# A change to a kernel

A Trainium2 kernel in Tile. Each change is traced through the code before it is run; then its result is given, and at the end why.

## The reference

~~~python
import jax, jax.numpy as jnp
from jax import lax
import numpy as np
D_MODEL = 1024
BATCH = 1
SEQ = 1024
DEPTH = 1
CHUNK = 64
N_META = 16
Q_BLOCK = 128
EPS = 1e-6
ROPE_THETA = 10000.0
CONV_W = 256
CONV_K = 3
MLA_HEADS = 8
QK_NOPE = 64
QK_ROPE = 32
QK_HEAD = QK_NOPE + QK_ROPE
V_HEAD = 64
MLA_W = MLA_HEADS * V_HEAD
Q_RANK = 256
KV_RANK = 128
RET_HEADS = 4
RET_HEAD = 64
RET_W = RET_HEADS * RET_HEAD
D_MIX = CONV_W + MLA_W + RET_W
IN_SPLITS = (CONV_W, CONV_W, CONV_W, CONV_W, Q_RANK, KV_RANK, QK_ROPE, MLA_W, RET_W, RET_W, RET_W, RET_W)
D_IN = int(np.sum(IN_SPLITS))
IN_OFFSETS = tuple(int(o) for o in np.cumsum(IN_SPLITS)[:-1])
kernel_name = "hybrid_conv_mla_retention_trunk"
def rms_norm(x, w):
    xf = x.astype(jnp.float32)
    y = xf * lax.rsqrt(jnp.mean(xf * xf, axis=-1, keepdims=True) + EPS)
    return (y * w.astype(jnp.float32)).astype(x.dtype)
def rope_tables(n_pos, dim, dtype):
    inv = 1.0 / (ROPE_THETA ** (jnp.arange(0, dim, 2, dtype=jnp.float32) / dim))
    ang = jnp.arange(n_pos, dtype=jnp.float32)[:, None] * inv[None, :]
    return jnp.cos(ang).astype(dtype), jnp.sin(ang).astype(dtype)
def apply_rope(x, cos, sin):
    x1, x2 = jnp.split(x, 2, axis=-1)
    c = cos[:, None, :]
    s = sin[:, None, :]
    return jnp.concatenate([x1 * c - x2 * s, x1 * s + x2 * c], axis=-1)
def chunk_ids(n):
    pos = jnp.arange(n)
    return jnp.where(pos < N_META, 0, 1 + (pos - N_META) // CHUNK)
def short_conv_mixer(xin, b, c, z, conv_w, conv_b):
    L = xin.shape[1]
    u = jnp.pad(c * xin, ((0, 0), (CONV_K - 1, 0), (0, 0)))
    y = conv_b
    for j in range(CONV_K):
        y = y + u[:, j:j + L] * conv_w[j]
    return b * y * jax.nn.silu(z)
def mla_mixer(c_q, c_kv, k_rope, z, q_a_norm, w_uq, kv_a_norm, w_ukv, q_norm, k_norm, cos, sin):
    B, L, _ = c_q.shape
    q = (rms_norm(c_q, q_a_norm) @ w_uq).reshape(B, L, MLA_HEADS, QK_HEAD)
    kv = (rms_norm(c_kv, kv_a_norm) @ w_ukv).reshape(B, L, MLA_HEADS, QK_NOPE + V_HEAD)
    k_nope, v = kv[..., :QK_NOPE], kv[..., QK_NOPE:]
    k_r = jnp.broadcast_to(k_rope[:, :, None, :], (B, L, MLA_HEADS, QK_ROPE))
    k = jnp.concatenate([k_nope, k_r], axis=-1)
    q = rms_norm(q, q_norm)
    k = rms_norm(k, k_norm)
    q = jnp.concatenate([q[..., :QK_NOPE], apply_rope(q[..., QK_NOPE:], cos, sin)], axis=-1)
    k = jnp.concatenate([k[..., :QK_NOPE], apply_rope(k[..., QK_NOPE:], cos, sin)], axis=-1)
    Lp = -(-L // Q_BLOCK) * Q_BLOCK
    pad = ((0, 0), (0, Lp - L), (0, 0), (0, 0))
    q = jnp.pad(q, pad)
    k = jnp.pad(k, pad)
    v = jnp.pad(v, pad)
    cid = chunk_ids(Lp)
    n_blk = Lp // Q_BLOCK
    q_blocks = q.reshape(B, n_blk, Q_BLOCK, MLA_HEADS, QK_HEAD).transpose(1, 0, 2, 3, 4)
    cid_blocks = cid.reshape(n_blk, Q_BLOCK)
    scale = QK_HEAD ** -0.5
    neg = jnp.finfo(jnp.float32).min
    def attend(args):
        qb, qc = args
        s = jnp.einsum('bqhd,bkhd->bhqk', qb, k).astype(jnp.float32) * scale
        mask = cid[None, :] <= qc[:, None]
        s = jnp.where(mask[None, None], s, neg)
        p = jax.nn.softmax(s, axis=-1).astype(v.dtype)
        return jnp.einsum('bhqk,bkhd->bqhd', p, v)
    o = lax.map(attend, (q_blocks, cid_blocks))
    o = o.transpose(1, 0, 2, 3, 4).reshape(B, Lp, MLA_W)[:, :L]
    return o * jax.nn.silu(z)
def retention_mixer(q, k, v, z, ret_norm, cos, sin):
    B, L, _ = q.shape
    dt = q.dtype
    q = apply_rope(q.reshape(B, L, RET_HEADS, RET_HEAD), cos, sin)
    k = apply_rope(k.reshape(B, L, RET_HEADS, RET_HEAD), cos, sin) * (RET_HEAD ** -0.5)
    v = v.reshape(B, L, RET_HEADS, RET_HEAD)
    front = CHUNK - N_META
    back = (-(front + L)) % CHUNK
    pad = ((0, 0), (front, back), (0, 0), (0, 0))
    n_chk = (front + L + back) // CHUNK
    qc = jnp.pad(q, pad).reshape(B, n_chk, CHUNK, RET_HEADS, RET_HEAD)
    kc = jnp.pad(k, pad).reshape(B, n_chk, CHUNK, RET_HEADS, RET_HEAD)
    vc = jnp.pad(v, pad).reshape(B, n_chk, CHUNK, RET_HEADS, RET_HEAD)
    log_g = jnp.log1p(-jnp.exp2(-5.0 - jnp.arange(RET_HEADS, dtype=jnp.float32)))
    idx = jnp.arange(CHUNK, dtype=jnp.float32)
    intra_decay = jnp.exp(log_g[:, None, None] * jnp.abs(idx[:, None] - idx[None, :])).astype(dt)
    kv_decay = jnp.exp(log_g[:, None] * (CHUNK - 1.0 - idx)[None, :]).astype(dt)
    q_decay = jnp.exp(log_g[:, None] * (idx + 1.0)[None, :]).astype(dt)
    chunk_decay = jnp.exp(log_g * CHUNK).astype(dt)
    s = jnp.einsum('bnchd,bnmhd->bnhcm', qc, kc) * intra_decay
    o_intra = jnp.einsum('bnhcm,bnmhd->bnchd', s, vc)
    kv = jnp.einsum('bnmhd,hm,bnmhe->nbhde', kc, kv_decay, vc)
    def step(state, kv_n):
        return state * chunk_decay[None, :, None, None] + kv_n, state
    _, prev = lax.scan(step, jnp.zeros_like(kv[0]), kv)
    o_cross = jnp.einsum('bnchd,nbhde->bnche', qc, prev) * q_decay.T[None, None, :, :, None]
    o = (o_intra + o_cross).reshape(B, n_chk * CHUNK, RET_HEADS, RET_HEAD)[:, front:front + L]
    o = rms_norm(o, ret_norm).reshape(B, L, RET_W)
    return o * jax.nn.silu(z)
def setup_inputs(seed: int = 0) -> dict:
    key = jax.random.key(seed)
    ks = jax.random.split(key, 16)
    f32 = jnp.float32
    def nrm(k, shape, scale):
        return jax.random.normal(k, shape, f32) * scale
    def gain(k, shape):
        return 1.0 + 0.05 * jax.random.normal(k, shape, f32)
    return {
        "x": jax.random.normal(ks[0], (BATCH, SEQ, D_MODEL), f32),
        "meta_tokens": nrm(ks[1], (N_META, D_MODEL), 1.0),
        "ln_w": gain(ks[2], (DEPTH, D_MODEL)),
        "w_in": nrm(ks[3], (DEPTH, D_MODEL, D_IN), D_MODEL ** -0.5),
        "w_out": nrm(ks[4], (DEPTH, D_MIX, D_MODEL), D_MIX ** -0.5),
        "conv_w": nrm(ks[5], (DEPTH, CONV_K, CONV_W), CONV_K ** -0.5),
        "conv_b": nrm(ks[6], (DEPTH, CONV_W), 0.02),
        "q_a_norm": gain(ks[7], (DEPTH, Q_RANK)),
        "w_uq": nrm(ks[8], (DEPTH, Q_RANK, MLA_HEADS * QK_HEAD), Q_RANK ** -0.5),
        "kv_a_norm": gain(ks[9], (DEPTH, KV_RANK)),
        "w_ukv": nrm(ks[10], (DEPTH, KV_RANK, MLA_HEADS * (QK_NOPE + V_HEAD)), KV_RANK ** -0.5),
        "q_norm": gain(ks[11], (DEPTH, QK_HEAD)),
        "k_norm": gain(ks[12], (DEPTH, QK_HEAD)),
        "ret_norm": gain(ks[13], (DEPTH, RET_HEAD)),
    }
def reference(x, meta_tokens, ln_w, w_in, w_out, conv_w, conv_b, q_a_norm, w_uq, kv_a_norm, w_ukv,
              q_norm, k_norm, ret_norm):
    B = x.shape[0]
    meta = jnp.broadcast_to(meta_tokens[None].astype(x.dtype), (B, N_META, D_MODEL))
    h = jnp.concatenate([meta, x], axis=1)
    L = h.shape[1]
    cos_m, sin_m = rope_tables(L, QK_ROPE, h.dtype)
    cos_r, sin_r = rope_tables(L, RET_HEAD, h.dtype)
    for l in range(DEPTH):
        u = rms_norm(h, ln_w[l])
        (cx, cb, cc, cz, cq, ckv, krope, mz, rq, rk, rv, rz) = jnp.split(u @ w_in[l], IN_OFFSETS, axis=-1)
        y_conv = short_conv_mixer(cx, cb, cc, cz, conv_w[l], conv_b[l])
        y_mla = mla_mixer(cq, ckv, krope, mz, q_a_norm[l], w_uq[l], kv_a_norm[l], w_ukv[l],
                          q_norm[l], k_norm[l], cos_m, sin_m)
        y_ret = retention_mixer(rq, rk, rv, rz, ret_norm[l], cos_r, sin_r)
        y = jnp.concatenate([y_conv, y_mla, y_ret], axis=-1)
        h = h + y @ w_out[l]
    return h[:, N_META:]
_drawn_inputs = setup_inputs
def setup_inputs(seed=0):
    import zlib
    import numpy as np
    out = dict(_drawn_inputs(seed))
    spreads = {}
    factors = {'conv_b': 33.472,
     'q_a_norm': 8.0,
     'kv_a_norm': 8.0,
     'q_norm': 8.0,
     'k_norm': 8.0,
     'ret_norm': 13.873}
    for name, (base, spread) in spreads.items():
        noise = np.random.default_rng([zlib.crc32(name.encode()), seed]).standard_normal(out[name].shape)
        drawn = base * np.exp(spread * noise) if base else spread * noise
        out[name] = __import__('jax').numpy.asarray(drawn.astype(out[name].dtype))
    for name, factor in factors.items():
        out[name] = (out[name] * factor).astype(out[name].dtype)
    return out
~~~

## The kernel

This version passes the check below. Parts that the changes do not touch are left out, as marked.

~~~python
import math
import concourse.bass as bass
import concourse.tile as tile
from concourse import mybir
from concourse.masks import make_identity
F32 = mybir.dt.float32
F32R = mybir.dt.float32r
BF16 = mybir.dt.bfloat16
AF = mybir.ActivationFunctionType
ALU = mybir.AluOpType
AX = mybir.AxisListType
P = 128
D = 1024
KT = D // P
NM = 16
SEQ = 1024
NT = SEQ // P
L = NM + SEQ
H = 8
EPS = 1e-6
BIG = 2.0 ** 100
UNITS = ["mz", "A", "r0", "r1", "c0", "c1"]
UCOLS = {"mz": 512, "A": 416, "r0": 512, "r1": 512, "c0": 512, "c1": 512}
UOFF = {}
# ... lines 25 to 28 left out
WTOT = _o
V_LN, V_QA, V_KVA, V_QN, V_KN, V_CW, V_CB, V_RN = 0, 8, 10, 11, 12, 13, 19, 21
NV = 22
C_TA = 0
C_TB = C_TA + 9 * 32
C_RA = C_TB + 9 * 32
C_RB = C_RA + 9 * 64
C_DT = C_RB + 9 * 64
C_EQ = C_DT + 4 * P
C_KD = C_EQ + 4
C_KM = C_KD + 4
C_G = C_KM + 4
NC_ = C_G + 2
def trunk(tc, ins, outs):
    from contextlib import ExitStack
    nc = tc.nc
    PSUM = bass.MemoryType.PSUM
# ... lines 46 to 48 left out
    def pool(name, bufs=1, **kw):
        st = ExitStack()
        p = st.enter_context(tc.tile_pool(name=name, bufs=bufs, reuse_waits="tile", **kw))
        return p, st.close
    top = ExitStack()
    NA, NW, GA = 4, 11, 0
    cp = top.enter_context(tc.tile_pool(name="cp", bufs=1))
    wp = top.enter_context(tc.tile_pool(name="wp", bufs=12))
    wsp = top.enter_context(tc.tile_pool(name="wsp", bufs=3))
    hp_pool = top.enter_context(tc.tile_pool(name="hpp", bufs=2))
    dp = top.enter_context(tc.tile_pool(name="dp", bufs=1, space=bass.MemoryType.DRAM))
    vxe = cp.tile([P, 3, 9], F32, name="vxe")
    q_s = dp.tile([NT, P, 768], F32, name="q_s")
    k_s = dp.tile([NT, P, 768], F32, name="k_s")
    v_s = dp.tile([L, 512], F32, name="v_s")
    mz_s = dp.tile([4, P, SEQ], F32, name="mz_s")
    y_s = dp.tile([4, P, SEQ], F32, name="y_s")
    p_s = dp.tile([2, SEQ, 512], F32, name="p_s")
    vec = cp.tile([P, NV], F32, name="vec")
    wrow = cp.tile([P, 128], F32, name="wrow")
    ident = cp.tile([P, P], F32, name="ident")
    make_identity(nc, ident)
    acts = cp.tile([P, 1], F32, name="acts")
    half_neg = cp.tile([P, 16], F32, name="half_neg")
    nc.gpsimd.memset(half_neg, -0.5)
    ones = cp.tile([P, P], F32, name="ones")
    nc.gpsimd.memset(ones, 1.0)
    vx = cp.tile([P, 9], F32, name="vx")
    r = cp.tile([P, 9], F32, name="r")
    kmh = cp.tile([96, H, NM], F32R, name="kmh")
    kml = cp.tile([96, H, NM], F32R, name="kml")
    wqk = cp.tile([P, 1], F32, name="wqk")
    def rsqrt(out, in_, n, rows=P):
        nc.gpsimd.tensor_tensor(out, in_, half_neg[:rows, :n], op=ALU.pow)
    def split(hi, lo, src, scale=None, lo_eng=None):
        if scale is None:
            nc.scalar.copy(hi, src)
            (lo_eng or nc.vector).tensor_tensor(lo, src, hi.bitcast(F32), op=ALU.subtract)
        else:
            nc.scalar.activation(hi, src, AF.Copy, scale=scale)
            nc.vector.scalar_tensor_tensor(lo, src, scale, hi.bitcast(F32), op0=ALU.mult, op1=ALU.subtract)
    def mm3(out, l_, r_, first, last):
        for i, (x_, y_) in enumerate(((l_[0], r_[0]), (l_[0], r_[1]), (l_[1], r_[0]))):
            nc.tensor.matmul(out, lhsT=x_, rhs=y_, start=first and i == 0, stop=last and i == 2)
    def load_w(u, k, eng=None, between=None):
        n = UCOLS[u]
        st = wsp.tile([P, 512], F32, tag="ws", name=f"ws_{u}{k}")
        o = UOFF[u] + k * n
        (eng or nc.sync).dma_start(st[:, :n], win_d[:, o:o + n])
        if between:
            between()
        hi = wp.tile([P, 512], F32R, tag="wh", name=f"wh_{u}{k}")
        lo = wp.tile([P, 512], F32R, tag="wl", name=f"wl_{u}{k}")
        split(hi[:, :n], lo[:, :n], st[:, :n], lo_eng=nc.gpsimd if k % 3 == 2 else nc.vector)
        return hi, lo
    def tok(t):
        return (0, NM) if t == 8 else (NM + t * P, P)
    pend, now, born = [], [0], [0]
    def later(fn):
        pend.append((born[0], fn))
    def step():
        now[0] += 1
        due = sorted(pend, key=lambda e: e[0])
        pend.clear()
        for born[0], fn in due:
            fn()
        born[0] = now[0]
# ... lines 116 to 118 left out
    conp, close_con = pool("conp", side="right")
    con = conp.tile([P, NC_], F32, name="con")
    tabs = conp.tile([P, 4, 9, 32], F32, name="tabs")
    xap, close_xa = pool("xap", side="right")
    HA = NM + SEQ // 2
    XA, XB = [], []
    def X(k, lo_, n):
        src, o = (XA, lo_) if lo_ < HA else (XB, lo_ - HA)
        return [x[:, o:o + n] for x in src[k]]
    def work(tag, name, dtype=F32):
        if tag in ("t0", "t1", "t2"):
            return wkc.tile([P, 512], dtype, tag=tag, name=name, bufs=2 if tag == "t1" else 3)
        return wka.tile([P, 512], dtype, tag=tag, name=name)
    def hk(name):
        return hp_pool.tile([P, 1536], F32, tag="k", name=name)
    rb = xbp.tile([P, L], F32, name="rb")
    with tc.tile_pool(name="ps0", bufs=1, space=PSUM, reuse_waits="tile") as ps0:
        warm = work("t3", "warm")[:, :256]
        nc.vector.memset(warm, 0.0)
        warm2 = ps0.tile([P, 512], F32, tag="rps", name="warm2", bufs=2)
# ... lines 139 to 141 left out
        def rest(b, g, a, ks=range(KT)):
            for k in ks:
                mm3(a, [w[:, b * P:b * P + P] for w in wmz[k]], X(k, NM + g * 512, 512), k == 0, k == KT - 1)
        accs = {bg: ps0.tile([P, 512], F32, name=f"mz{bg[0]}{bg[1]}") for bg in ((2, 1), (2, 0), (1, 1), (1, 0), (0, 1), (0, 0))}
        wmz = []
        for k in range(KT):
            st = hp_pool.tile([P, 1536], F32, tag="kq"[k % 2], name=f"xs{k}")
# ... lines 149 to 157 left out
            def split_x(src, p, o, n, c):
                x = [p.tile([P, n], F32R, name=f"x{c}{i}{k}") for i in "hl"]
                split(x[0], x[1], st[:, o:o + n], scale=ln)
                src.append(x)
            def first():
                nc.sync.dma_start(st[:, HA:], xT_d[:, NV + HA:NV + L])
                split_x(XA, xap, 0, HA, "a")
# ... lines 165 to 174 left out
        ssh = cp.tile([P, 2, 9], F32, name="ssh")
        nc.gpsimd.memset(ssh, float(D // 2))
        for g, ts_ in enumerate(((0, 1, 2, 3), (4, 5, 6, 7), (8,))):
# ... lines 178 to 196 left out
        def r_row(g):
            dg = work("t2", f"dg{g}").rearrange("p (t q) -> p t q", t=4)
            rps = ps0.tile([P, 512], F32, tag="rps", name=f"rps{g}", bufs=2)
            nc.vector.tensor_tensor(dg, ident[:, None, :].to_broadcast([P, 4, P]),
                                    r[:, 4 * g:4 * g + 4, None].to_broadcast([P, 4, P]), op=ALU.mult)
            nc.tensor.matmul(rps, lhsT=ones, rhs=dg.rearrange("p t q -> p (t q)"), start=True, stop=True)
            nc.vector.tensor_copy(rb[:, NM + g * 512:NM + g * 512 + 512], rps)
# ... lines 204 to 209 left out
        for g in range(2):
            accs[3, g] = ps0.tile([P, 512], F32, tag="rps", name=f"mz3{g}", bufs=2)
# ... lines 212 to 226 left out
    def pst(tag, name):
        return (psj if tag == "pj" else psw).tile([P, 512], F32, tag=tag, name=name)
# ... lines 229 to 231 left out
    uq = [hp_pool.tile([P, 2, 768], F32R, tag="q", name=f"uq{i}") for i in range(2)]
    uk = [hp_pool.tile([P, 2, 512], F32R, tag="v", name=f"uk{i}") for i in range(2)]
    for i, (src, u_, j, sc) in enumerate([(wuq_d[:, 0, :], uq, 0, V_QA), (wuq_d[:, 1, :], uq, 1, V_QA + 1),
                                          (wukv_d[:, :512], uk, 0, V_KVA), (wukv_d[:, 512:], uk, 1, V_KVA)]):
        n = src.shape[-1]
        st = wka.tile([P, 768], F32, tag="sq", name=f"ust{i}", bufs=1)
# ... lines 238 to 245 left out
    def small(tag, name, n):
        return wka.tile([P, n], F32, tag=tag, name=name)
    def a_proj(t):
        t0, rows = tok(t)
        c0 = 0 if t != 8 else 256
        ps = pst("pj", f"A{t}")
        for k in range(KT):
            mm3(ps[:rows, c0:416], X(k, t0, rows), [w[:, c0:416] for w in wA[k]], k == 0, k == KT - 1)
        later(lambda: a_lat(t, ps))
    def a_lat(t, ps):
        _, rows = tok(t)
        R = slice(0, rows)
        isq = t != 8
        c0 = 0 if isq else 256
# ... lines 260 to 262 left out
        b0 = c0 // P
# ... lines 264 to 284 left out
    def a_up(t, ckv, ct, ss, m, kro):
        _, rows = tok(t)
        R = slice(0, rows)
# ... lines 288 to 319 left out
        sq = wka.tile([P, 768], F32, tag="sq", name=f"qsq{t}", bufs=1)
        for j in range(2):
            nc.scalar.copy(qo[:, 4 * j:4 * j + 4], qps[j][:, :384].rearrange("p (h d) -> p h d", h=4))
        qr = wka.tile([P, 2, H, 32], F32, tag="qr", name=f"qr{t}", bufs=1)
# ... lines 324 to 337 left out
    def a_meta(ko):
        kp = pst("a", "kmp")
        for h in range(H):
            nc.tensor.transpose(out=kp[:96, h * NM:h * NM + NM], in_=ko[:NM, h], identity=ident[:NM, :NM])
        split(kmh, kml, kp[:96, :H * NM].rearrange("p (h m) -> p h m", h=H))
    def r_meta():
        dg = work("t2", "dg2")
        rps = pst("a", "rps2")
        nc.vector.tensor_scalar(dg[:NM, :NM], ident[:NM, :NM], r[:NM, 8:9], None, op0=ALU.mult)
        nc.tensor.matmul(rps[:, :NM], lhsT=ones[:NM], rhs=dg[:NM, :NM], start=True, stop=True)
        nc.vector.tensor_copy(rb[:, :NM], rps[:, :NM])
    for t in [8] + list(range(NT)):
# ... lines 350 to 353 left out
        if t == 3:
            wr = [[load_w("r0", k) for k in range(KT)]]
    rA = con[:, C_RA:C_RB].rearrange("p (t d) -> p t d", t=9)
    rB = con[:, C_RB:C_DT].rearrange("p (t d) -> p t d", t=9)
    DT = con[:, C_DT:C_EQ].rearrange("p (h c) -> p h c", h=4)
    state = [cp.tile([P, P], F32, name=f"state{u}") for u in range(2)]
    for u in range(2):
        nc.gpsimd.memset(state[u], 0.0)
    oz = {}
    def r_proj(u, t):
        t0, rows = tok(t)
        cs = slice(0, 512) if t != 8 else slice(128, 384)
        ps = pst("pj", f"r{u}_{t}")
        for k in range(KT):
            mm3(ps[:rows, cs], X(k, t0, rows), [w[:, cs] for w in wr[u][k]], k == 0, k == KT - 1)
        later(lambda: r_rope(u, t, ps))
    def r_rope(u, t, ps):
        _, rows = tok(t)
        R = slice(0, rows)
        isq = t != 8
        cs = slice(0, 512) if isq else slice(128, 384)
        rtf = work("t0", f"rt{u}_{t}")
        rt = rtf.rearrange("p (a d) -> p a d", a=8)
# ... lines 377 to 386 left out
        kw = wka.tile([P, 2, 64], F32, tag="kw", name=f"kw{u}_{t}")
        kd0 = (C_KD if isq else C_KM) + 2 * u
        for j in range(2):
            nc.gpsimd.tensor_scalar(kw[R, j], qk[R, 2 + j], con[R, kd0 + j:kd0 + j + 1], 1.0, op0=ALU.mult, op1=ALU.mult)
        qs = None
        if isq:
            tp = pst("a", f"rtp{u}_{t}")
            for j in range(2):
                nc.tensor.transpose(out=tp[:, j * P:j * P + P], in_=qk[:, 2 * j:2 * j + 2], identity=ident)
            qs = work("t2", f"qs{u}_{t}").rearrange("p (a q) -> p a q", a=4)
            nc.scalar.copy(qs[:, :2], tp[:, :256].rearrange("p (a q) -> p a q", a=2))
            if t % 4 == 0:
                oz[u, t // 4] = (work("t3", f"osb{u}_{t}"), work("t4", f"zsb{u}_{t}"))
            zs = oz[u, t // 4][1].rearrange("p (t d) -> p t d", t=4)[:, t % 4]
            nc.scalar.activation(zs, rtf[:, 384:], AF.Tanh, scale=0.5)
            nc.vector.scalar_tensor_tensor(zs, zs, 1.0, rtf[:, 384:], op0=ALU.add, op1=ALU.mult)
        later(lambda: r_score(u, t, rt, qs, kw))
    def r_score(u, t, rt, qs, kw):
        _, rows = tok(t)
        R = slice(0, rows)
        stt = state[u]
        if t != 8:
            sp = [pst("b", f"rsp{u}_{t}_{j}") for j in range(2)]
            for j in range(2):
                js = slice(64 * j, 64 * j + 64)
                nc.tensor.matmul(sp[j][:, :P], lhsT=qs[js, 1], rhs=qs[js, 0], start=True, stop=True)
                nc.vector.tensor_tensor(qs[:, 2 + j], sp[j][:, :P], DT[:, 2 * u + j], op=ALU.mult)
            op = pst("c", f"rop{u}_{t}")
            nc.tensor.matmul(op[:, :P], lhsT=qs[:, 0], rhs=stt, start=True, stop=False)
            later(lambda: r_out(u, t, rt, qs, op))
        if t != NT - 1:
            up = pst("a", f"rup{u}_{t}")
            for j in range(2):
                nc.tensor.matmul(up[64 * j:64 * j + 64, :64], lhsT=kw[R, j], rhs=rt[R, 4 + j], start=True, stop=True)
            for j in range(2):
                js = slice(64 * j, 64 * j + 64)
                nc.vector.scalar_tensor_tensor(stt[js, js], stt[js, js], con[js, C_G + u:C_G + u + 1], up[js, :64],
                                               op0=ALU.mult, op1=ALU.add)
    def r_out(u, t, rt, qs, op):
        for j in range(2):
            nc.tensor.matmul(op[:, 64 * j:64 * j + 64], lhsT=qs[:, 2 + j], rhs=rt[:, 4 + j], start=False, stop=j == 1)
        osb, zsb = oz[u, t // 4]
        nc.scalar.copy(osb[:, (t % 4) * P:(t % 4) * P + P], op[:, :P])
        if t % 4 == 3:
            r_norm(u, t, osb, zsb)
    def r_norm(u, t, osb, zsb):
# ... lines 433 to 437 left out
        so = wka.tile([P, 4, 2], F32, tag="so", name=f"so{u}_{t}")
# ... lines 439 to 445 left out
        def fin():
            yp = pst("a", f"yp{u}_{t}")
            for j in range(4):
                nc.tensor.transpose(out=yp[:, j * P:j * P + P], in_=yr[:, j * P:j * P + P], identity=ident)
            nc.scalar.copy(yt, yp)
            g = t // 4
            nc.sync.dma_start(y_s[2 + u][:, g * 512:g * 512 + 512], yt)
# ... lines 453 to 462 left out
    def feat(u, b, lo_, n, name):
        pp = pst("pj", name)
        for k in range(KT):
            mm3(pp[:, :n], [w[:, b * P:b * P + P] for w in wc[u][k]], X(k, lo_, n), k == 0, k == KT - 1)
        step()
        return pp
    def load_pair(hp):
        qt = hp_pool.tile([P, NT, 192], F32, tag="q", name=f"q{hp}")
        kt = hp_pool.tile([P, NT, 192], F32, tag="k", name=f"k{hp}")
        vt = hp_pool.tile([P, NT, 128], F32, tag="v", name=f"v{hp}")
        nc.sync.dma_start(kt, k_s.rearrange("t p c -> p t c")[:, :, hp * 192:hp * 192 + 192])
        nc.sync.dma_start(qt, q_s.rearrange("t p c -> p t c")[:, :, hp * 192:hp * 192 + 192])
        nc.sync.dma_start(vt, v_s[:SEQ, hp * 128:hp * 128 + 128].rearrange("(b p) c -> p b c", p=P))
        return qt, kt, vt
# ... lines 477 to 494 left out
        yv = work("t0", f"yv{u}_{g}")
# ... lines 496 to 507 left out
        nc.gpsimd.tensor_tensor(yv, yv, z, op=ALU.mult)
        nc.gpsimd.tensor_tensor(yv, yv, rg, op=ALU.mult)
        cy[u, g] = yv
    def conv_cb(u, g):
        yv = cy[u, g]
        pb = feat(u, 2, NM + g * 512, 512, f"cb{u}_{g}")
        nc.vector.tensor_tensor(yv, pb, yv, op=ALU.mult)
        nc.sync.dma_start(y_s[u][:, g * 512:g * 512 + 512], yv)
# ... lines 516 to 522 left out
    pairs = [load_pair(0)]
    def load_wo(k, g):
        wh = wp.tile([P, 512], F32R, tag="wh", name=f"woh{k}_{g}")
        wl = wp.tile([P, 512], F32R, tag="wl", name=f"wol{k}_{g}")
        st = at1.tile([P, 512], F32, tag="wst", name=f"wos{k}_{g}", bufs=4)
        nc.sync.dma_start(st, wout_d[:, k, g * 512:g * 512 + 512])
        wo[k, g] = (wh, wl)
        def cut():
            if k >= 6:
                nc.gpsimd.tensor_scalar(st, st, vec[:, V_RN:V_RN + 1], 1.0, op0=ALU.mult, op1=ALU.mult)
            split(wh, wl, st, lo_eng=nc.gpsimd)
        return cut
    wo, Y = {}, {}
    LA = 4
    FILL = [[0, 0, 1, 2, 2, 3, 3, 4], [0, 1, 3, 3, 4, 5, 6, 7]] + [[0, 1, 2, 3, 3, 5, 6, 7]] * 5 + [[0, 1, 2, 3, 5, 6, 6, 7]]
    PACE = [8 * h + t for h in range(H) for t in FILL[h]]
    QK = (3, 3, 4, 4)
    ON_DVE = ((4, 4), (5, 4), (6, 4), (7, 4))
    PM_DVE = (1, 2, 3)
# ... lines 542 to 545 left out
    LP = L + 4
    kp_, close_kp = pool("kp", side="right")
    at1, close_at1 = pool("at1", 3, side="right")
    ps1, close_ps1 = pool("ps1", space=PSUM)
    kT = [[kp_.tile([104, LP], F32R, name=f"kt{i}{s}") for s in "hl"] for i in range(2)]
    qT = [[kp_.tile([104, SEQ], F32R, name=f"qt{i}{s}") for s in "hl"] for i in range(2)]
    msk = at1.tile([P, LP], F32, tag="pr", name="msk")
    nc.sync.dma_start(msk[96:104, :SEQ], ins["qmask"])
    msk2 = at1.tile([P, LP], F32, tag="pr", name="msk2")
    nc.sync.dma_start(msk2[96:104], ins["kmask"])
    for i in range(2):
        nc.vector.tensor_copy(qT[i][0][96:104], msk[96:104, :SEQ])
        nc.vector.tensor_copy(kT[i][0][96:104], msk2[96:104])
        for j in range(2):
            nc.gpsimd.memset(kT[i][j][:96, L:].bitcast(mybir.dt.uint32), 0)
        nc.gpsimd.memset(qT[i][1][96:104].bitcast(mybir.dt.uint32), 0)
        nc.gpsimd.memset(kT[i][1][96:104].bitcast(mybir.dt.uint32), 0)
    late = {}
    pm = [at1.tile([P, 4, 32], F32, name=f"pm{i}", bufs=1) for i in range(2)]
    for i in range(2):
        nc.gpsimd.memset(pm[i], 0.0)
    def pst(tag, name):
        if tag == "s":
            return ps1.tile([P, 1024], F32, tag=tag, name=name, bufs=2)
        if tag == "pj":
            return psj.tile([P, 512], F32, tag=tag, name=name)
        if tag == "tr" or "ps2" not in late:
            return ps1.tile([P, 512], F32, tag="tr", name=name, bufs=2)
        return late["ps2"].tile([P, 512], F32, tag="f" if tag == "f" else "x", name=name)
    if True:
        def qk_t(h, g, which):
            qt, kt, _ = pairs[h // 2]
            cs = slice(96 * (h % 2), 96 * (h % 2) + 96)
            tp = pst("tq", f"{'qk'[which]}Tp{h}_{g}")
            src = (qt, kt)[which]
            for j in range(4):
                nc.tensor.transpose(out=tp[:96, j * P:j * P + P], in_=src[:, 4 * g + j, cs], identity=ident)
            if which == 0:
                gs = slice(g * 512, g * 512 + 512)
                split(qT[h % 2][0][:96, gs], qT[h % 2][1][:96, gs], tp[:96], scale=wqk[:96])
            else:
                gs = slice(NM + g * 512, NM + g * 512 + 512)
                if g == 0:
                    for i, m_ in enumerate((kmh, kml)):
                        nc.gpsimd.tensor_copy(kT[h % 2][i][:96, :NM], m_[:, h].bitcast(F32))
                split(kT[h % 2][0][:96, gs], kT[h % 2][1][:96, gs], tp[:96])
        prs, pts = {}, {}
        def score(h, t):
            ts_ = slice(t * P, t * P + P)
            nk = NM + P * (t + 1)
            nb = -(-nk // 512)
            w = 2 * (-(-nk // (2 * nb)))
            sm = at1.tile([P, 12], F32, tag="smx", name=f"smx{h}_{t}", bufs=LA + 1)
            chunks = []
            for i in range(0, nb, 2):
                n = min(2, nb - i)
                sp = pst("s", f"S{h}_{t}_{i}").rearrange("p (b c) -> p b c", b=2)
                for j in range(n):
                    mm3(sp[:, j, :w], [q[:, ts_] for q in qT[h % 2]], [k[:, (i + j) * w:(i + j) * w + w] for k in kT[h % 2]], True, True)
                nc.vector.tensor_reduce(sm[:, i // 2:i // 2 + 1], sp[:, :n, :w], axis=AX.XY, op=ALU.max, negate=True)
                chunks.append((sp[:, :n, :w], i * w, (i + n) * w, n))
            nch = len(chunks)
            mx = sm[:, 0:1]
            if nch > 1:
                nc.vector.tensor_reduce(sm[:, 4:5], sm[:, :nch], axis=AX.X, op=ALU.min)
                mx = sm[:, 4:5]
            pr = (at1 if (h * NT + t) % (LA + 1) < 3 else late["at2"]).tile([P, LP], F32, tag="pr", name=f"pr{h}_{t}")
            for i, (sp, c0, c1, n) in enumerate(chunks):
                e = nc.scalar.activation(pr[:, c0:c1].rearrange("p (b c) -> p b c", b=n), sp, AF.Exp, bias=mx, accum_out=sm[:, 5 + i:6 + i])
            late["act"] = e.ins
            sm_ = sm[:, 5:6]
            if nch > 1:
                nc.vector.tensor_reduce(sm[:, 8:9], sm[:, 5:5 + nch], axis=AX.X, op=ALU.add)
                sm_ = sm[:, 8:9]
            nc.vector.reciprocal(sm[:, 9:10], sm_)
            nc.gpsimd.tensor_scalar(pm[(2 * h + t // 4) % 2][:, t % 4, :NM], pr[:, nk - NM:nk], sm[:, 9:10], 1.0, op0=ALU.mult, op1=ALU.mult)
            nc.gpsimd.tensor_scalar(pr[:, :nk - NM], pr[:, :nk - NM], sm[:, 9:10], 1.0, op0=ALU.mult, op1=ALU.mult)
            prs[h, t] = pr
        def p_t(h, t):
            g, tt = t // 4, t % 4
            if tt == 0:
                pts[h, g] = late["ptp"].tile([P, 4 * g + 4, 4, P], F32, tag=f"pt{g}", name=f"pt{h}_{g}")
            pt, pr = pts[h, g], prs.pop((h, t))
            for b0 in range(0, t + 1, 4):
                nb = min(4, t + 1 - b0)
                tp = pst("tr", f"pTp{h}_{t}_{b0}")
                for b in range(nb):
                    c0 = (b0 + b) * P
                    tr_ = nc.tensor.transpose(out=tp[:, b * P:b * P + P], in_=pr[:, c0:c0 + P], identity=ident)
                late["pe"] = tr_.ins
                src = tp[:, :nb * P].rearrange("p (b q) -> p b q", q=P)
                if (t, b0) in ON_DVE:
                    nc.vector.tensor_copy(pt[:, b0:b0 + nb, tt], src)
                else:
                    nc.scalar.copy(pt[:, b0:b0 + nb, tt], src)
            if tt == 3:
                par = (2 * h + g) % 2
                tp = pst("tr", f"mTp{h}_{g}")
                nc.tensor.transpose(out=tp[:, :P], in_=pm[par].rearrange("p t m -> p (t m)"), identity=ident)
                for i in range(4):
                    ms = slice(32 * i, 32 * i + 32)
                    if i in PM_DVE:
                        nc.vector.tensor_copy(late["ptm"][par][ms, i], tp[ms, 64:P])
                    else:
                        nc.scalar.copy(late["ptm"][par][ms, i], tp[ms, 64:P])
        def attend(h, g):
            hp, hh = h // 2, h % 2
            nj = 4 * g + 4
            pt, vt = pts.pop((h, g)), pairs[hp][2]
            op = pst("o", f"o{h}_{g}")
            pick = (slice(0, 4, 3), slice(1, 3))
            for b in range(nj):
                src = pt[:, b].rearrange("p (a t) (c q) -> p a (t c) q", a=2, c=2)
                lv = vt[:, b, 64 * hh:64 * hh + 64]
                j = max(0, b - 4 * g)
                for cg in range(2):
                    one = (3, 2)[cg]
                    parts = [((slice(0, 2), pick[cg]), 0, 256)] if j == 0 else []
                    if j == 1:
                        parts.append(((0, one), 64, 128))
                    if j in (1, 2):
                        parts.append(((1, pick[cg]), 128, 256))
                    if j == 3:
                        parts.append(((1, one), 192, 256))
                    for (i_, c_), c0, c1 in parts:
                        nc.tensor.matmul(op[64 * cg:64 * cg + 64, c0:c1], lhsT=lv, rhs=src[:, i_, c_], start=b == 0, stop=False)
            for cg in range(2):
                nc.tensor.matmul(op[64 * cg:64 * cg + 64, :256].rearrange("p (a c q) -> p a c q", a=2, q=64)[:, :, 1 - cg],
                                 lhsT=vr[:, g, 64 * h:64 * h + 64], rhs=late["ptm"][(2 * h + g) % 2][:, 1 - cg::2],
                                 start=False, stop=True)
            yv = ym[hp][64 * hh:64 * hh + 64, 512 * g:512 * g + 512].rearrange("p (a c q) -> p a c q", a=2, q=64)
            for cg in range(2):
                ys = yv[:, :, pick[cg]]
                nc.vector.tensor_tensor(ys, op[64 * cg:64 * cg + 64, :256].rearrange("p (a c q) -> p a c q", a=2, q=64), ys, op=ALU.mult)
        ysp = {}
        def y_split(t):
            src = wsp.tile([P, 512], F32, tag="ws", name=f"ysrc{t}")
            nc.sync.dma_start(src.rearrange("p (k q) -> p k q", k=4), y_s.rearrange("k p q -> p k q")[:, :, t * P:t * P + P])
            ysp[t] = [at1.tile([P, 4, P], F32R, tag=f"y{c}", name=f"y{c}{t}", bufs=2) for c in "hl"]
            split(ysp[t][0], ysp[t][1], src.rearrange("p (k q) -> p k q", k=4), lo_eng=nc.gpsimd)
        def partial(t, g, i):
            if i == 0:
                late["acc"] = pst("f", f"part{t}_{g}")
            mm3(late["acc"], [y[:, i] for y in ysp[t]], wo[(0, 1, 6, 7)[i], g], i == 0, i == 3)
            if i == 3:
                xt = wsp.tile([P, 512], F32, tag="ws", name=f"xp{t}_{g}")
                nc.sync.dma_start(xt, x_d[t * P:t * P + P, g * 512:g * 512 + 512])
                nc.vector.scalar_tensor_tensor(xt, late["acc"], 0.5, xt, op0=ALU.mult, op1=ALU.add)
                late["sp"] = nc.sync.dma_start(p_s[g, t * P:t * P + P], xt).ins
        seq = [(h, t) for h in range(H) for t in range(NT)]
# ... lines 696 to 718 left out
    ymp = top.enter_context(tc.tile_pool(name="ymp", bufs=1, reuse_waits="tile"))
    ym = [ymp.tile([P, SEQ], F32, name=f"ym{i}") for i in range(4)]
    for i in range(4):
        nc.sync.dma_start(ym[i], mz_s[i])
    late["at2"], close_at2 = pool("at2", LA - 2)
    late["ptp"], close_ptp = pool("ptp")
    late["ptm"] = [late["ptp"].tile([P, 4, 64], F32, name=f"ptm{i}") for i in range(2)]
    vr = late["ptp"].tile([P, 2, 512], F32, name="vr")
    for x in late["ptm"] + [vr]:
        nc.gpsimd.memset(x, 0.0)
    for i in range(8):
        nc.sync.dma_start(vr[32 * (i % 4):32 * (i % 4) + NM, i // 4], v_s[P * (i + 1):P * (i + 1) + NM])
    late["ps2"], close_ps2 = pool("ps2", space=PSUM, side="right")
    for t in range(3, LA):
        score(0, t)
    for n in range(len(seq) + 1):
        if n + LA < len(seq):
            score(*seq[n + LA])
        if n < len(seq):
            h, t = seq[n]
            p_t(h, t)
            if t == 0 and h in (0, 2, 4):
                pairs.append(load_pair(h // 2 + 1))
            for i, a in enumerate(QK):
                if h + 2 < H and t == a:
                    qk_t(h + 2, *((0, 1), (0, 0), (1, 1), (1, 0))[i])
        if 1 <= n and seq[n - 1][1] % 4 == 3:
            attend(seq[n - 1][0], seq[n - 1][1] // 4)
        if n < len(seq):
            h, t = seq[n]
            if n < 4 or h == 6 and t >= 4 or h == 7 and t >= 6:
                with tc.issue_after(late["act"]):
                    cuts.pop(0)()
            if (h, t // 4) in ((6, 0), (7, 1)):
                with tc.issue_after(late["sp"]):
                    cuts.append(load_wo(2 + t % 4, h - 6))
            if h in (6, 7) and t == 6:
                Y[h - 4] = [hp_pool.tile([P, 1536], F32R, tag=c, name=f"y{c}{h}")[:, :SEQ] for c in "qk"]
                split(Y[h - 4][0], Y[h - 4][1], ym[h - 6])
            for m in range(8 * NT):
                if PACE[m] == n:
# ... lines 760 to 768 left out
    if True:
        accs = [psum.tile([P, 512], F32, tag=f"o{i}", name=f"out0_{i}") for i in range(NT)]
        while cuts:
            cuts.pop(0)()
        def finish(t, g, acc, c0=0, c1=512):
            n = c1 - c0
            xt = oo.tile([P, 512], F32, tag="xr", name=f"xr{g}_{t}_{c0}")[:, :n]
            nc.sync.dma_start(xt, p_s[g, t * P:t * P + P, c0:c1])
            ot = oo.tile([P, 512], F32, tag="ot", name=f"ot{g}_{t}_{c0}")[:, :n]
            nc.vector.scalar_tensor_tensor(ot, acc[:, c0:c1], 0.5, xt, op0=ALU.mult, op1=ALU.add)
            nc.scalar.dma_start(out_d[t * P:t * P + P, g * 512 + c0:g * 512 + c1], ot)
        for k in range(2, 6):
            if k >= 4:
                Y[k] = [yo.tile([P, SEQ], F32R, name=f"y{s}{k}") for s in "hl"]
# ... lines 783 to 787 left out
        for t in range(NT):
            acc = psum.tile([P, 512], F32, tag=f"o{t}", name=f"out1_{t}")
            for c0, c1 in ((0, 256), (256, 512)) if t == NT - 1 else ((0, 512),):
# ... lines 791 to 793 left out
                acc = psum.tile([P, 512], F32, tag="o0", name="out1_8") if (t, c0) == (NT - 1, 0) else None
# ... lines 795 to 801 left out
    def tiles(a):
        o = np.zeros((P, 9, a.shape[1]), f)
        o[:, :8] = a[NM:].reshape(8, P, -1).transpose(1, 0, 2)
        o[:NM, 8] = a[:NM]
        return o.reshape(P, -1)
# ... lines 807 to 830 left out
def _layout(a):
    import numpy as np
    f = np.float32
    A = {k: np.asarray(v) for k, v in a.items()}
# ... lines 835 to 866 left out
def kernel(**inputs):
    import numpy as np
    import concourse.bacc as bacc
    from concourse.bass_utils import run_bass_kernel_spmd
    arrays = _layout(inputs)
    nc = bacc.Bacc("TRN2", target_bir_lowering=False, num_devices=1)
    ins = {k: nc.dram_tensor(f"in_{k}", v.shape, F32, kind="ExternalInput").ap() for k, v in arrays.items()}
    outs = {"out": nc.dram_tensor("out_0", (SEQ, D), F32, kind="ExternalOutput").ap()}
    with tile.TileContext(nc, schedule_with_timeline_sim=True) as tc:
        trunk(tc, ins, outs)
    res = run_bass_kernel_spmd(nc, [{f"in_{k}": v for k, v in arrays.items()}], core_ids=[0])
    return res.results[0]["out_0"].reshape(1, SEQ, D)
~~~

## The check

Each version is built for the chip and then run in the instruction-level simulator with its race detector on. The run must end, and the outputs must be finite and agree with the reference within bounds. A version can fail by a data race, a semaphore race, a deadlock, NaN or inf, wrong values, a read of memory that it has not written, or a refusal by the build. The simulator fills memory that was never written with NaN and refuses most reads of bytes that still belong to an earlier tile. Tile gives a tile its slot at its first write; tiles of one tag take their slots in the order in which the code first writes them, while other ready work may be reordered; a deadlock over slots is found when the kernel is built. The race detector takes semaphore waits and drains, with what follows from them, as order. Queue order serves between TensorE's matmuls and transposes, except in the row-tile case below; on another engine it does not order a compute instruction's write after an earlier compute instruction's read, whatever the distance. It also counts as data races, when nothing orders them, two engines on one PSUM bank and 32-partition quadrant, reads included; two matmuls from different row tiles of one tiling mode into one bank and quadrant; and two Pool instructions in which different Q7 cores both read or both write the same 16 partitions, the cores being counted from each operand's start partition. A wait on an engine's compute instruction covers its earlier compute instructions. Most reads of SBUF or PSUM bytes last written under another tensor's name are refused, padding included.

## Change 1, to the kernel above

~~~diff
--- before.py
+++ after.py
@@ -89,7 +89,8 @@
             nc.vector.scalar_tensor_tensor(lo, src, scale, hi.bitcast(F32), op0=ALU.mult, op1=ALU.subtract)
     def mm3(out, l_, r_, first, last):
         for i, (x_, y_) in enumerate(((l_[0], r_[0]), (l_[0], r_[1]), (l_[1], r_[0]))):
-            nc.tensor.matmul(out, lhsT=x_, rhs=y_, start=first and i == 0, stop=last and i == 2)
+            m = nc.tensor.matmul(out, lhsT=x_, rhs=y_, start=first and i == 0, stop=last and i == 2)
+        return m.ins
     def load_w(u, k, eng=None, between=None):
         n = UCOLS[u]
         st = wsp.tile([P, 512], F32, tag="ws", name=f"ws_{u}{k}")
@@ -359,6 +360,9 @@
     state = [cp.tile([P, P], F32, name=f"state{u}") for u in range(2)]
     for u in range(2):
         nc.gpsimd.memset(state[u], 0.0)
+    qbd = [conp.tile([P, 2, P], F32, name=f"qbd{i}") for i in range(3)]
+    for x in qbd:
+        nc.gpsimd.memset(x, 0.0)
     oz = {}
     def r_proj(u, t):
         t0, rows = tok(t)
@@ -395,6 +399,10 @@
                 nc.tensor.transpose(out=tp[:, j * P:j * P + P], in_=qk[:, 2 * j:2 * j + 2], identity=ident)
             qs = work("t2", f"qs{u}_{t}").rearrange("p (a q) -> p a q", a=4)
             nc.scalar.copy(qs[:, :2], tp[:, :256].rearrange("p (a q) -> p a q", a=2))
+            qb = qbd[(u * NT + t) % 3]
+            for j in range(2):
+                js = slice(64 * j, 64 * j + 64)
+                nc.scalar.copy(qb[js, j], tp[js, :P])
             if t % 4 == 0:
                 oz[u, t // 4] = (work("t3", f"osb{u}_{t}"), work("t4", f"zsb{u}_{t}"))
             zs = oz[u, t // 4][1].rearrange("p (t d) -> p t d", t=4)[:, t % 4]
@@ -406,21 +414,19 @@
         R = slice(0, rows)
         stt = state[u]
         if t != 8:
-            sp = [pst("b", f"rsp{u}_{t}_{j}") for j in range(2)]
-            for j in range(2):
-                js = slice(64 * j, 64 * j + 64)
-                nc.tensor.matmul(sp[j][:, :P], lhsT=qs[js, 1], rhs=qs[js, 0], start=True, stop=True)
-                nc.vector.tensor_tensor(qs[:, 2 + j], sp[j][:, :P], DT[:, 2 * u + j], op=ALU.mult)
+            sp = pst("b", f"rsp{u}_{t}")[:, :2 * P].rearrange("p (j q) -> p j q", j=2)
+            nc.tensor.matmul(sp, lhsT=qs[:, 1], rhs=qbd[(u * NT + t) % 3], start=True, stop=True)
+            nc.vector.tensor_tensor(qs[:, 2:], sp, DT[:, 2 * u:2 * u + 2], op=ALU.mult)
             op = pst("c", f"rop{u}_{t}")
             nc.tensor.matmul(op[:, :P], lhsT=qs[:, 0], rhs=stt, start=True, stop=False)
             later(lambda: r_out(u, t, rt, qs, op))
         if t != NT - 1:
             up = pst("a", f"rup{u}_{t}")
-            for j in range(2):
-                nc.tensor.matmul(up[64 * j:64 * j + 64, :64], lhsT=kw[R, j], rhs=rt[R, 4 + j], start=True, stop=True)
+            nc.tensor.matmul(up[:, :P], lhsT=kw[R].rearrange("p j d -> p (j d)"),
+                             rhs=rt[R, 4:6].rearrange("p j d -> p (j d)"), start=True, stop=True)
             for j in range(2):
                 js = slice(64 * j, 64 * j + 64)
-                nc.vector.scalar_tensor_tensor(stt[js, js], stt[js, js], con[js, C_G + u:C_G + u + 1], up[js, :64],
+                nc.vector.scalar_tensor_tensor(stt[js, js], stt[js, js], con[js, C_G + u:C_G + u + 1], up[js, js],
                                                op0=ALU.mult, op1=ALU.add)
     def r_out(u, t, rt, qs, op):
         for j in range(2):
@@ -533,37 +539,33 @@
             split(wh, wl, st, lo_eng=nc.gpsimd)
         return cut
     wo, Y = {}, {}
-    LA = 4
+    LA = 3
     FILL = [[0, 0, 1, 2, 2, 3, 3, 4], [0, 1, 3, 3, 4, 5, 6, 7]] + [[0, 1, 2, 3, 3, 5, 6, 7]] * 5 + [[0, 1, 2, 3, 5, 6, 6, 7]]
     PACE = [8 * h + t for h in range(H) for t in FILL[h]]
-    QK = (3, 3, 4, 4)
-    ON_DVE = ((4, 4), (5, 4), (6, 4), (7, 4))
-    PM_DVE = (1, 2, 3)
+    QK = (4, 4, 5, 5)
+    LAG = 4
     close_wka()
     close_xa()
     close_con()
     close_psw()
-    LP = L + 4
+    LP, LQ = L + 4, L + NM
     kp_, close_kp = pool("kp", side="right")
     at1, close_at1 = pool("at1", 3, side="right")
     ps1, close_ps1 = pool("ps1", space=PSUM)
     kT = [[kp_.tile([104, LP], F32R, name=f"kt{i}{s}") for s in "hl"] for i in range(2)]
     qT = [[kp_.tile([104, SEQ], F32R, name=f"qt{i}{s}") for s in "hl"] for i in range(2)]
-    msk = at1.tile([P, LP], F32, tag="pr", name="msk")
+    msk = at1.tile([P, LQ], F32, tag="pr", name="msk")
     nc.sync.dma_start(msk[96:104, :SEQ], ins["qmask"])
-    msk2 = at1.tile([P, LP], F32, tag="pr", name="msk2")
-    nc.sync.dma_start(msk2[96:104], ins["kmask"])
+    msk2 = at1.tile([P, LQ], F32, tag="pr", name="msk2")
+    nc.sync.dma_start(msk2[96:104, :LP], ins["kmask"])
     for i in range(2):
         nc.vector.tensor_copy(qT[i][0][96:104], msk[96:104, :SEQ])
-        nc.vector.tensor_copy(kT[i][0][96:104], msk2[96:104])
+        nc.vector.tensor_copy(kT[i][0][96:104], msk2[96:104, :LP])
         for j in range(2):
             nc.gpsimd.memset(kT[i][j][:96, L:].bitcast(mybir.dt.uint32), 0)
         nc.gpsimd.memset(qT[i][1][96:104].bitcast(mybir.dt.uint32), 0)
         nc.gpsimd.memset(kT[i][1][96:104].bitcast(mybir.dt.uint32), 0)
     late = {}
-    pm = [at1.tile([P, 4, 32], F32, name=f"pm{i}", bufs=1) for i in range(2)]
-    for i in range(2):
-        nc.gpsimd.memset(pm[i], 0.0)
     def pst(tag, name):
         if tag == "s":
             return ps1.tile([P, 1024], F32, tag=tag, name=name, bufs=2)
@@ -601,7 +603,7 @@
                 n = min(2, nb - i)
                 sp = pst("s", f"S{h}_{t}_{i}").rearrange("p (b c) -> p b c", b=2)
                 for j in range(n):
-                    mm3(sp[:, j, :w], [q[:, ts_] for q in qT[h % 2]], [k[:, (i + j) * w:(i + j) * w + w] for k in kT[h % 2]], True, True)
+                    late["pe"] = mm3(sp[:, j, :w], [q[:, ts_] for q in qT[h % 2]], [k[:, (i + j) * w:(i + j) * w + w] for k in kT[h % 2]], True, True)
                 nc.vector.tensor_reduce(sm[:, i // 2:i // 2 + 1], sp[:, :n, :w], axis=AX.XY, op=ALU.max, negate=True)
                 chunks.append((sp[:, :n, :w], i * w, (i + n) * w, n))
             nch = len(chunks)
@@ -609,7 +611,8 @@
             if nch > 1:
                 nc.vector.tensor_reduce(sm[:, 4:5], sm[:, :nch], axis=AX.X, op=ALU.min)
                 mx = sm[:, 4:5]
-            pr = (at1 if (h * NT + t) % (LA + 1) < 3 else late["at2"]).tile([P, LP], F32, tag="pr", name=f"pr{h}_{t}")
+            pr = (at1 if (h * NT + t) % (LA + 1) < 3 else late["at2"]).tile([P, LQ], F32, tag="pr", name=f"pr{h}_{t}")
+            nc.gpsimd.memset(pr[64:, nk:nk + NM], 0.0)
             for i, (sp, c0, c1, n) in enumerate(chunks):
                 e = nc.scalar.activation(pr[:, c0:c1].rearrange("p (b c) -> p b c", b=n), sp, AF.Exp, bias=mx, accum_out=sm[:, 5 + i:6 + i])
             late["act"] = e.ins
@@ -618,65 +621,64 @@
                 nc.vector.tensor_reduce(sm[:, 8:9], sm[:, 5:5 + nch], axis=AX.X, op=ALU.add)
                 sm_ = sm[:, 8:9]
             nc.vector.reciprocal(sm[:, 9:10], sm_)
-            nc.gpsimd.tensor_scalar(pm[(2 * h + t // 4) % 2][:, t % 4, :NM], pr[:, nk - NM:nk], sm[:, 9:10], 1.0, op0=ALU.mult, op1=ALU.mult)
-            nc.gpsimd.tensor_scalar(pr[:, :nk - NM], pr[:, :nk - NM], sm[:, 9:10], 1.0, op0=ALU.mult, op1=ALU.mult)
+            nc.gpsimd.tensor_scalar(pr[:, :nk], pr[:, :nk], sm[:, 9:10], 1.0, op0=ALU.mult, op1=ALU.mult)
             prs[h, t] = pr
+        tds = {}
         def p_t(h, t):
-            g, tt = t // 4, t % 4
-            if tt == 0:
-                pts[h, g] = late["ptp"].tile([P, 4 * g + 4, 4, P], F32, tag=f"pt{g}", name=f"pt{h}_{g}")
-            pt, pr = pts[h, g], prs.pop((h, t))
-            for b0 in range(0, t + 1, 4):
-                nb = min(4, t + 1 - b0)
-                tp = pst("tr", f"pTp{h}_{t}_{b0}")
-                for b in range(nb):
-                    c0 = (b0 + b) * P
-                    tr_ = nc.tensor.transpose(out=tp[:, b * P:b * P + P], in_=pr[:, c0:c0 + P], identity=ident)
-                late["pe"] = tr_.ins
-                src = tp[:, :nb * P].rearrange("p (b q) -> p b q", q=P)
-                if (t, b0) in ON_DVE:
-                    nc.vector.tensor_copy(pt[:, b0:b0 + nb, tt], src)
-                else:
-                    nc.scalar.copy(pt[:, b0:b0 + nb, tt], src)
-            if tt == 3:
-                par = (2 * h + g) % 2
-                tp = pst("tr", f"mTp{h}_{g}")
-                nc.tensor.transpose(out=tp[:, :P], in_=pm[par].rearrange("p t m -> p (t m)"), identity=ident)
+            p, odd = divmod(t, 2)
+            nk, d0, nd = NM + P * (t + 1), t * odd, 4 * p + 3
+            pr = prs.pop((h, t))
+            if not odd:
+                pts[h, p] = late["ptp"].tile([P, 4, nd, 32], F32, tag=f"pt{p}", name=f"pt{h}_{p}")
+                if t >= 4:
+                    tds[p] = late["ptp"].tile([P, 4, nd, 32], F32, tag=f"td{p}", name=f"td{h}_{p}")
+            if t < 4:
+                tp = pst("tr", f"pTp{h}_{t}")
+                for b in range(t + 1):
+                    late["pe"] = nc.tensor.transpose(out=tp[:, b * P:b * P + P], in_=pr[:, b * P:b * P + P], identity=ident).ins
+                nc.scalar.copy(pts[h, p][:, :, d0:d0 + t + 1].rearrange("p i d q -> p d i q"),
+                               tp[:, :P * (t + 1)].rearrange("p (d i q) -> p d i q", i=4, q=32))
+            else:
+                nc.vector.transpose(tds[p][:, :, d0:d0 + t + 1].rearrange("p m d q -> p d m q"),
+                                    pr[:, :nk - NM].rearrange("p (d m k) -> p d m k", m=4, k=32))
+            par, r = (2 * h + t // 4) % 2, 32 * (t % 4)
+            for i in (2, 3):
+                nc.vector.transpose(late["ptm"][par][r:r + 32, t % 4, 32 * i - 64:32 * i - 32], pr[32 * i:32 * i + 32, nk - NM:nk + NM])
+            if t >= 4 and odd:
                 for i in range(4):
-                    ms = slice(32 * i, 32 * i + 32)
-                    if i in PM_DVE:
-                        nc.vector.tensor_copy(late["ptm"][par][ms, i], tp[ms, 64:P])
-                    else:
-                        nc.scalar.copy(late["ptm"][par][ms, i], tp[ms, 64:P])
+                    for m in range(4):
+                        nc.sync.dma_start(pts[h, p][32 * m:32 * m + 32, i], tds[p][32 * i:32 * i + 32, m])
         def attend(h, g):
             hp, hh = h // 2, h % 2
-            nj = 4 * g + 4
-            pt, vt = pts.pop((h, g)), pairs[hp][2]
-            op = pst("o", f"o{h}_{g}")
-            pick = (slice(0, 4, 3), slice(1, 3))
-            for b in range(nj):
-                src = pt[:, b].rearrange("p (a t) (c q) -> p a (t c) q", a=2, c=2)
+            vt = pairs[hp][2]
+            op = pst("o", f"o{h}_{g}")[:, :256].rearrange("p (a t j q) -> p a t j q", a=2, t=2, j=2)
+            half = [slice(64 * cg, 64 * cg + 64) for cg in range(2)]
+            for b in range(4 * g + 4):
                 lv = vt[:, b, 64 * hh:64 * hh + 64]
-                j = max(0, b - 4 * g)
-                for cg in range(2):
-                    one = (3, 2)[cg]
-                    parts = [((slice(0, 2), pick[cg]), 0, 256)] if j == 0 else []
-                    if j == 1:
-                        parts.append(((0, one), 64, 128))
-                    if j in (1, 2):
-                        parts.append(((1, pick[cg]), 128, 256))
-                    if j == 3:
-                        parts.append(((1, one), 192, 256))
-                    for (i_, c_), c0, c1 in parts:
-                        nc.tensor.matmul(op[64 * cg:64 * cg + 64, c0:c1], lhsT=lv, rhs=src[:, i_, c_], start=b == 0, stop=False)
+                for a in range(2):
+                    n = 2 * (2 * g + a) + 1
+                    t0 = max(0, b - n + 1)
+                    if t0 > 1:
+                        continue
+                    src = pts[h, 2 * g + a]
+                    for cg in range(2):
+                        x = src[:, cg::2, b + n * t0:b + n + 1:n].rearrange("p j t q -> p t j q")
+                        nc.tensor.matmul(op[half[cg], a, t0:], lhsT=lv, rhs=x, start=b == a == 0, stop=False)
             for cg in range(2):
-                nc.tensor.matmul(op[64 * cg:64 * cg + 64, :256].rearrange("p (a c q) -> p a c q", a=2, q=64)[:, :, 1 - cg],
-                                 lhsT=vr[:, g, 64 * h:64 * h + 64], rhs=late["ptm"][(2 * h + g) % 2][:, 1 - cg::2],
+                nc.tensor.matmul(op[half[cg], :, :, 1], lhsT=vrs[hp][:, g, 64 * hh:64 * hh + 64],
+                                 rhs=late["ptm"][(2 * h + g) % 2][:, :, 32 * cg:32 * cg + 32].rearrange("p (a t) q -> p a t q", a=2),
                                  start=False, stop=True)
-            yv = ym[hp][64 * hh:64 * hh + 64, 512 * g:512 * g + 512].rearrange("p (a c q) -> p a c q", a=2, q=64)
+            yv = ym[hp][64 * hh:64 * hh + 64, 512 * g:512 * g + 512].rearrange("p (t j c q) -> p c t j q", j=2, c=2, q=32)
             for cg in range(2):
-                ys = yv[:, :, pick[cg]]
-                nc.vector.tensor_tensor(ys, op[64 * cg:64 * cg + 64, :256].rearrange("p (a c q) -> p a c q", a=2, q=64), ys, op=ALU.mult)
+                nc.vector.tensor_tensor(yv[:, cg], op[half[cg]].rearrange("p a t j q -> p (a t) j q"), yv[:, cg], op=ALU.mult)
+        vrs = {}
+        def load_rest(hp):
+            vrs[hp] = late["ptp"].tile([P, 2, P], F32, tag="vr", name=f"vr{hp}", bufs=2)
+            nc.gpsimd.memset(vrs[hp], 0.0)
+            for g in range(2):
+                r0 = P * (4 * g + 1)
+                for i in range(4):
+                    nc.sync.dma_start(vrs[hp][32 * i:32 * i + NM, g], v_s[r0 + P * i:r0 + P * i + NM, P * hp:P * hp + P])
         ysp = {}
         def y_split(t):
             src = wsp.tile([P, 512], F32, tag="ws", name=f"ysrc{t}")
@@ -723,15 +725,13 @@
     late["at2"], close_at2 = pool("at2", LA - 2)
     late["ptp"], close_ptp = pool("ptp")
     late["ptm"] = [late["ptp"].tile([P, 4, 64], F32, name=f"ptm{i}") for i in range(2)]
-    vr = late["ptp"].tile([P, 2, 512], F32, name="vr")
-    for x in late["ptm"] + [vr]:
+    for x in late["ptm"]:
         nc.gpsimd.memset(x, 0.0)
-    for i in range(8):
-        nc.sync.dma_start(vr[32 * (i % 4):32 * (i % 4) + NM, i // 4], v_s[P * (i + 1):P * (i + 1) + NM])
+    load_rest(0)
     late["ps2"], close_ps2 = pool("ps2", space=PSUM, side="right")
     for t in range(3, LA):
         score(0, t)
-    for n in range(len(seq) + 1):
+    for n in range(len(seq) + LAG):
         if n + LA < len(seq):
             score(*seq[n + LA])
         if n < len(seq):
@@ -739,11 +739,12 @@
             p_t(h, t)
             if t == 0 and h in (0, 2, 4):
                 pairs.append(load_pair(h // 2 + 1))
+                load_rest(h // 2 + 1)
             for i, a in enumerate(QK):
                 if h + 2 < H and t == a:
                     qk_t(h + 2, *((0, 1), (0, 0), (1, 1), (1, 0))[i])
-        if 1 <= n and seq[n - 1][1] % 4 == 3:
-            attend(seq[n - 1][0], seq[n - 1][1] // 4)
+        if n >= LAG and seq[n - LAG][1] % 4 == 3:
+            attend(seq[n - LAG][0], seq[n - LAG][1] // 4)
         if n < len(seq):
             h, t = seq[n]
             if n < 4 or h == 6 and t >= 4 or h == 7 and t >= 6:
~~~

### Trace

1. The diff, hunk by hunk.
   - `mm3` returns its last instruction.
   - Three `qbd` tiles `[P,2,P]` in `conp` are zeroed on Pool.
   - `r_rope` adds two ScalarE copies from `tp` into `qb`.
   - `r_score` uses one "b" PSUM tile, a block-diagonal matmul, and one `up` matmul of 128 columns.
   - `LA` 4→3, `QK` (4,4,5,5), `LAG` 4; `pr` widens to `LQ` = 1056; `pm` goes.
   - `score` sets `late["pe"]`, zeroes `pr[64:, nk:nk+NM]` and scales `pr[:, :nk]`.
   - `p_t` has tags `pt0..3`, `td2`, `td3`, VectorE 32×32 transposes and 16 DMAs.
   - `attend` has new indexing; `vr` becomes `vrs`, two slots of tag "vr".
   - The loop runs to `len(seq) + LAG`.

2. Retention scores. `tp[:, :P]` holds the transposed queries of two heads, head j in rows 64j..64j+63. `qb[js, j]` receives only those rows, and the rest is zero from the memset. With `lhsT=qs[:, 1]`, K=128, block j sums head j's 64 rows plus zeros. The output is 256 fp32 columns, 1 KiB of a bank. `qs[:, 2:]`, `sp` and `DT[:, 2u:2u+2]` are all `[P,2,P]`. Indices (u*8+t)%3 run 0,1,2,0; r_score(t) is queued by r_rope(t) and traced before r_rope(t+3). Tile orders that reuse through the recorded accesses.

3. State update. `kw[R]` flattens to 128 columns, and `rt[R, 4:6]` is columns 256 to 383. For t=8 the projection fills 128:384, so both heads' values exist. `up[js, js]` is the diagonal block; its partition base equals that of `stt[js, js]`, so the two heads do not mix.

4. Space. `qbd` adds 3072 bytes to the early phase, whose total cannot be formed from the printed lines. For attention, in bytes per partition: old `pr` 5×4176=20880, `pm` 1024, `pt` 8192+16384, `vr` 4096, sum 50576. New: `pr` 4×4224=16896, `pt` 512×(3+7+11+15)=18432, `td` 512×26=13312, `vr` 2×1024=2048, sum 50688. That is +112, less one `smx` of 48. With 32-byte rounding, old `pr` is 4192 each and `smx` 64, so the net change is −32. No clear overflow follows.

5. Columns of `pr`. For t=0, nk=144, w=144, and the memset covers 144..159. For t=4, nk=656, nb=2, w=328, exactly 656. For t=7, nk=1040, nb=3, w=348, so Exp writes 0..1043 while the memset covers 1040..1055. Does Exp put something nonzero over the zeros? Those four padding keys already enter `accum_out` in the passing version's softmax sum; a value that is not negligible would spoil that sum. The exact mask is in `_consts`, left out. The memset is traced before Exp, and the overlap gives a write order. Rows 64 and up of nk..nk+15 are therefore written before any read, and 1056 is in bounds.

6. Pool cores: the memset starts at partition 64 and the scaling at 0, so different cores serve partition 64. Within one tile their bytes are disjoint (nk.. against ..nk), but the rule goes by the 16 partitions, so the pair still has to be ordered. A new tile's memset over old scaled bytes is held by the old tile's readers, and those waited for the scaling. Does every old byte have such a reader? PE or VectorE reads `:nk-NM`, and the small VectorE transposes read rows 64+ of the tail. Tail rows 0..63 have none, but the memset does not touch those.

7. `pr` slots. Score index n+3 takes the slot of n−1: indices 0,1,2 go to `at1`, 3 to `at2`, 4 to `at1` again. p_t(n−1) was traced one trip earlier. `range(3, 3)` is empty; the opening scores sit in omitted lines, as index 3 now starts at n=0.

8. Transposed blocks. Even t=2p fills d=0..2p; odd t fills d=2p+1..4p+2; together nd=4p+3. For t=5, p=2: d0=5, six entries, 5..10, nd=11. For t<4, PE transposes at most 512 columns, and the copy puts key on the partition and query quadrant in i. For t≥4 the VectorE block transpose gives td[32i+k, m, d, q]; the DMA moves it to pt[32m+k, i, d, q]. All nd entries are written before the odd-t DMAs. Each side walks partitions in dim 0, legal for DMA.

9. Tail: `pr[32i:32i+32, nk-16:nk+16]` is 32×32 and lands in `ptm[r:r+32, t%4]`. Rows 0..63 need no tail, since those 16 keys lie in the second chunk, masked for them. Other t%4 sections stay zero from the memset. `vrs` rows 32i..32i+15 hold v_s rows 128(4g+i+1)..+15, the last 1024..1039; other rows are zero.

10. `attend` indices. For p=0, n=1: b=0 picks d=0,1; b=1 gives t0=1 and d=2; b=2 skips. For p=3, n=7: b=0 picks 0 and 7; b=6 picks 6 and 13; b=7 picks 14; nd=15. `cg::2` picks quadrants cg and cg+2, and the output view `(t j c q)` places them at 64j+32cg. The tail goes to j=1, quadrant 2+cg, matching ptm column 32cg.

11. Written bits: `start=b == a == 0` is true only for b=0, a=0, once per partition half. By the Trainium skill's PSUM page, that clears the bits of the whole bank on those quadrants. The a=1 block then overwrites at b=0 and accumulates after. Its matmul follows on TensorE in the same tile and bank. Both columns of a start defined; no read of stale PSUM follows.

12. Reuse under LAG 4. attend(h,0) is at n=8h+7, before pt0 and ptm[0] are rewritten at 8h+8. attend(h,1) is at 8h+11, before td2's new tile and ptm[1] at 8h+12 and pt2 at 8h+13. qk_t(h+2) at t=4 follows score(h,7), traced in that same trip. The final attend is n=67, inside 68 trips.

13. Slot cycle: load_pair(2) and load_rest(2) at n=16 need slots read until attend(1,1), traced at n=19. Can they block it? Its pt DMAs are at n=13 and n=15, and its v and vr tiles are loaded. No instruction before it needs pair 2; qk_t(4) is at n=20. The waiting Pool memset is not ready, so ready `pr` memsets can go ahead. The passing version also traces load_pair(2) before attend(1,1). No forced cycle appears.

14. Weighing: no certain fault is found. The residual risks are the early-phase 3072 bytes, fp32 VectorE transpose acceptance, on which the Trainium skill does not give a dtype rule, and step 13's scheduling. The riskiest new access is the widened tail read, closed by `nc.gpsimd.memset(pr[64:, nk:nk+NM], 0.0)`. The forecast is a pass.

Verdict before the run: it passes the check (chance of passing: 77 in 100).

### Result

The version passed the check. It also gave the right result on a Trainium2 chip.

## Why change 1 passed

A near version gave wrong values:

~~~text
output 0 (1, 1024, 1024): relative error 2.151e-01 (under 2e-2 is asked for); farthest at (0, 912, 828): 14.076709747314453 for -3.968723773956299
~~~

From that version to this one:

~~~diff
--- before.py
+++ after.py
@@ -543,5 +543,5 @@
     FILL = [[0, 0, 1, 2, 2, 3, 3, 4], [0, 1, 3, 3, 4, 5, 6, 7]] + [[0, 1, 2, 3, 3, 5, 6, 7]] * 5 + [[0, 1, 2, 3, 5, 6, 6, 7]]
     PACE = [8 * h + t for h in range(H) for t in FILL[h]]
-    QK = (3, 3, 4, 4)
+    QK = (4, 4, 5, 5)
     LAG = 4
     close_wka()
~~~

The easiest place to break is the lead of `score` over the refill of `kT[h % 2]` and `qT[h % 2]`. With `LA = 3`, `score(*seq[n + LA])` traces `score(h, 7)` in trip n = 8h+4. `qk_t(h+2, ...)` writes into the same two-deep buffers. With `QK = (4, 4, 5, 5)` its first calls come in that same trip, but further down, so the last score of head h is traced before its keys are replaced.

The near version kept `QK = (3, 3, 4, 4)`. At n = 8h+3 it traced `qk_t` for (0, 1) and (0, 0), one trip before `score(h, 7)`. That score then read key columns 0 to 527 of head h+2 (16 meta and 512 others) against head h's queries in columns 896 to 1023. Only heads 0 to 5 have a refill. The message fits: finite values, relative error 2.151e-01, farthest at token 912, inside block 7 (896 to 1023).

The deciding rule comes from the code: buffers chosen by `h % 2` are ordered as traced, and Tile's waits preserve that order, right or wrong. In the kernel before the change, `LA = 4` traced `score(h, 7)` at n = 8h+3, ahead of `qk_t`.

The trace in hindsight. The forecast was right. Step 12 decided it: "qk_t(h+2) at t=4 follows score(h,7), traced in that same trip". This is exactly what the near version breaks. Step 14 names the widened tail read as the riskiest access, while the near run shows the refill order to be at least as fragile. Steps 4, 5 and 7 leaned on left-out lines: the early space total, the mask contents and the opening scores. The result settles that the build finds space and no slot cycle and accepts the fp32 VectorE transposes, and that the chip gives the right result with them.

To carry over. When a software pipeline's lookahead is shortened, recompute the trip in which the last reader of each hand-rotated buffer is traced, and check that every refill of that buffer is still traced after it; waits generated from trace order cannot reveal the mistake.
